# A change to a kernel

A Trainium2 kernel in Tile. Each change is traced through the code before it is run; then its result is given, and at the end why.

## The inputs

From the reference program:

~~~python
D_MODEL = 1024
BATCH = 1
SEQ = 2048
DEPTH = 1
CHUNK = 64
N_MIXERS = 3
PLE_DIM = 256
D_FF = 4 * D_MODEL
NORM_EPS = 1e-6
SSM_GROUP = 16
SSM_GROUPS = D_MODEL // SSM_GROUP
SSM_STATE = 64
DT_MIN = 1e-3
DT_MAX = 1e-1
CONV_WIDTH = 3
FOX_HEAD_DIM = 64
FOX_HEADS = D_MODEL // FOX_HEAD_DIM
Q_BLOCK = 128
N_SSM_LAYERS = len(range(0, DEPTH, N_MIXERS))
N_CONV_LAYERS = len(range(1, DEPTH, N_MIXERS))
N_FOX_LAYERS = len(range(2, DEPTH, N_MIXERS))
kernel_name = "interleaved_s5_shortconv_fox_trunk"
_drawn_inputs = setup_inputs
def setup_inputs(seed: int = 0) -> dict:
    key = jax.random.key(seed)
    ks = jax.random.split(key, 26)
    f32 = jnp.float32
    nrm = lambda k, shape, s: jax.random.normal(k, shape, f32) * s
    gain = lambda k, shape: 1.0 + 0.05 * jax.random.normal(k, shape, f32)
    ns, nc, nf = N_SSM_LAYERS, N_CONV_LAYERS, N_FOX_LAYERS
    G, P, H = SSM_GROUPS, SSM_STATE, SSM_GROUP
    lam_im_init = jnp.broadcast_to(jnp.arange(P, dtype=f32) * math.pi, (ns, G, P))
    return {
        "x": nrm(ks[0], (BATCH, SEQ, D_MODEL), 1.0),
        "p": nrm(ks[1], (DEPTH, BATCH, SEQ, PLE_DIM), 1.0),
        "norm_mix": gain(ks[2], (DEPTH, D_MODEL)),
        "norm_ffn": gain(ks[3], (DEPTH, D_MODEL)),
        "norm_ple": gain(ks[4], (DEPTH, D_MODEL)),
        "norm_final": gain(ks[5], (D_MODEL,)),
        "ssm_lam_re": -0.5 + 0.01 * jax.random.normal(ks[6], (ns, G, P), f32),
        "ssm_lam_im": lam_im_init + 0.01 * jax.random.normal(ks[7], (ns, G, P), f32),
        "ssm_log_dt": jax.random.uniform(ks[8], (ns, G), f32, math.log(DT_MIN), math.log(DT_MAX)),
        "ssm_b_re": nrm(ks[9], (ns, G, P, H), (2 * H) ** -0.5),
        "ssm_b_im": nrm(ks[10], (ns, G, P, H), (2 * H) ** -0.5),
        "ssm_c_re": nrm(ks[11], (ns, G, H, P), (2 * P) ** -0.5),
        "ssm_c_im": nrm(ks[12], (ns, G, H, P), (2 * P) ** -0.5),
        "ssm_d": nrm(ks[13], (ns, D_MODEL), 1.0),
        "ssm_w_glu": nrm(ks[14], (ns, D_MODEL, 2 * D_MODEL), D_MODEL ** -0.5),
        "conv_w_in": nrm(ks[15], (nc, D_MODEL, 3 * D_MODEL), D_MODEL ** -0.5),
        "conv_w": nrm(ks[16], (nc, CONV_WIDTH, D_MODEL), CONV_WIDTH ** -0.5),
        "conv_w_out": nrm(ks[17], (nc, D_MODEL, D_MODEL), D_MODEL ** -0.5),
        "fox_w_in": nrm(ks[18], (nf, D_MODEL, 3 * D_MODEL + FOX_HEADS), D_MODEL ** -0.5),
        "fox_b_f": 3.0 + 0.5 * jax.random.normal(ks[19], (nf, FOX_HEADS), f32),
        "fox_w_out": nrm(ks[20], (nf, D_MODEL, D_MODEL), D_MODEL ** -0.5),
        "mlp_w1": nrm(ks[21], (DEPTH, D_MODEL, D_FF), D_MODEL ** -0.5),
        "mlp_w2": nrm(ks[22], (DEPTH, D_FF, D_MODEL), D_FF ** -0.5),
        "ple_w": nrm(ks[23], (DEPTH, PLE_DIM, D_MODEL), PLE_DIM ** -0.5),
        "ple_gate_w": nrm(ks[24], (DEPTH, D_MODEL, D_MODEL), D_MODEL ** -0.5),
    }
def setup_inputs(seed=0):
    import zlib
    import numpy as np
    out = dict(_drawn_inputs(seed))
    spreads = {}
    factors = {'norm_mix': 2.73,
     'norm_ple': 26.102,
     'ssm_lam_re': 64.0,
     'ssm_log_dt': 2.669,
     'ssm_b_re': 10.042,
     'ssm_b_im': 9.838,
     'ssm_c_re': 3.74,
     'ssm_c_im': 10.011}
    for name, (base, spread) in spreads.items():
        noise = np.random.default_rng([zlib.crc32(name.encode()), seed]).standard_normal(out[name].shape)
        drawn = base * np.exp(spread * noise) if base else spread * noise
        out[name] = __import__('jax').numpy.asarray(drawn.astype(out[name].dtype))
    for name, factor in factors.items():
        out[name] = (out[name] * factor).astype(out[name].dtype)
    return out
~~~

## The kernel

This version passes the check below. Parts that the changes do not touch are left out, as marked.

~~~python
import math
from contextlib import ExitStack
import concourse.bass as bass
import concourse.tile as tile
from concourse import mybir
from concourse.masks import make_identity
from concourse._compat import with_exitstack
F32 = mybir.dt.float32
F32R = mybir.dt.float32r
I32 = mybir.dt.int32
AF = mybir.ActivationFunctionType
ALU = mybir.AluOpType
PSUM = bass.MemoryType.PSUM
DRAM = bass.MemoryType.DRAM
P = 128
L = 2048
D = 1024
G = 64
H = 16
S = 64
T = 8
C = 128
HALF = T * C
KT = D // P
DFF = 4 * D
PLE = 256
EPS = 1e-6
NOCT = 8
MAGIC = 12582912.0
SHARED = ("xl", "xn", "ym")
MANUAL = {mybir.EngineType.PE, mybir.EngineType.DVE, mybir.EngineType.Pool, mybir.EngineType.Activation}
# ... lines 32 to 55 left out
):
    nc = tc.nc
    pe, dve, act, pool, sp = nc.tensor, nc.vector, nc.scalar, nc.gpsimd, nc.sync
    xv = x[0].rearrange("(b c t) d -> b c t d", b=2, t=T)
    ov = out[0].rearrange("(b c t) d -> b c t d", b=2, t=T)
    pv = p[0, 0].rearrange("(b c t) d -> b c t d", b=2, t=T)
    def tt(o, a, b, op):
        return dve.tensor_tensor(out=o, in0=a, in1=b, op=op)
    def mul(o, a, b):
        return tt(o, a, b, ALU.mult)
    def add(o, a, b):
        return tt(o, a, b, ALU.add)
    def sub(o, a, b):
        return tt(o, a, b, ALU.subtract)
    def ts(o, a, s1, op0, s2=None, op1=None):
        if s2 is None:
            return dve.tensor_scalar(out=o, in0=a, scalar1=s1, scalar2=None, op0=op0)
        return dve.tensor_scalar(out=o, in0=a, scalar1=s1, scalar2=s2, op0=op0, op1=op1)
    def stt(o, a, s, b, op0, op1):
        return dve.scalar_tensor_tensor(out=o, in0=a, scalar=s, in1=b, op0=op0, op1=op1)
    def f32(ap):
        return ap.bitcast(F32)
    const = ctx.enter_context(tc.tile_pool(name="const", bufs=1))
    small = ctx.enter_context(tc.tile_pool(name="small", bufs=2))
    actp = ctx.enter_context(tc.tile_pool(name="actp", bufs=32))
    ps_tp = ctx.enter_context(tc.tile_pool(name="ps_tp", bufs=2, space=PSUM))
    ps_s5 = ctx.enter_context(tc.tile_pool(name="ps_s5", bufs=2, space=PSUM))
    sums0 = ExitStack()
    ps_x = sums0.enter_context(tc.tile_pool(name="ps_x", bufs=2, space=PSUM))
    ps_mm = None
    wp = ctx.enter_context(tc.tile_pool(name="wp", bufs=11, side="right"))
    dram = ctx.enter_context(tc.tile_pool(name="dram", bufs=1, space=DRAM))
    w_d = dram.tile([NOCT, P, 8 * P], F32, name="w_d")
    v_d = dram.tile([NOCT, P, 8 * P], F32, name="v_d")
    k_d = dram.tile([G, H, 15 * H], F32, name="k_d")
    y_d = dram.tile([KT, P, T, C], F32, name="y_d")
    pp_d = dram.tile([2, T, P, D], F32, name="pp_d")
    ident = const.tile([P, P], F32, name="ident")
    make_identity(nc, ident)
    al = const.tile([P, 8, NOCT, 2, 2, 4], F32, name="al")
    carry = const.tile([P, 2, 32], F32, name="carry")
    dve.memset(carry, 0.0)
    g_ffn = const.tile([P, KT], F32, name="g_ffn")
    g_ple = const.tile([P, KT], F32, name="g_ple")
    def rstd_steps(ss, n, name, res):
        v = small.tile([P, T], F32, tag="rs_v", name=f"v_{name}")[:, :n]
        ts(v, ss, 1.0 / D, ALU.mult, EPS, ALU.add)
        yield
        h = small.tile([P, T], I32, tag="rs_h", name=f"h_{name}")[:, :n]
        ts(h, v.bitcast(I32), 1, ALU.logical_shift_right)
        yield
        hf = small.tile([P, T], F32, tag="rs_f", name=f"hf_{name}")[:, :n]
        dve.tensor_copy(out=hf, in_=h)
        yield
        yi = small.tile([P, T], I32, tag="rs_i", name=f"yi_{name}")[:, :n]
# ... lines 111 to 113 left out
        for k in range(3):
            q = small.tile([P, T], F32, tag="rs_q", name=f"q{k}_{name}")[:, :n]
# ... lines 116 to 119 left out
            y2 = small.tile([P, T], F32, tag=f"rs_y{k}", name=f"y{k}_{name}", bufs=4 if k == 2 else 2)[:, :n]
# ... lines 121 to 125 left out
    def rstd_of(ss, n, name):
        res = []
        for _ in rstd_steps(ss, n, name, res):
            pass
        return res[0]
    def stat_loads(hb):
        tiles = []
        for t in range(T):
            for k in range(2):
                tl = actp.tile([P, 512], F32, tag="act", name=f"xld_{hb}_{t}_{k}")
                sp.dma_start(out=tl, in_=xv[hb, :, t, k * 512:(k + 1) * 512])
                tiles.append((t, k, tl))
        return tiles
    def stat_squares(hb, tiles, ss=None):
        if ss is None:
            ss = small.tile([P, 2, T], F32, tag="ss", name=f"ss_{hb}", bufs=1)
        for t, k, tl in tiles:
            act.activation(tl, tl, AF.Square, accum_out=ss[:, k, t:t + 1])
        return ss
    def stat_steps(hb, ss, res):
        s1 = small.tile([P, T], F32, tag="s1", name=f"s1_{hb}")
        add(s1, ss[:, 0], ss[:, 1])
        yield
        yield from rstd_steps(s1[:, :], T, f"x{hb}", res)
    s5 = ExitStack()
    par = s5.enter_context(tc.tile_pool(name="par", bufs=1, side="right"))
    tmp = ExitStack()
    pr0 = tmp.enter_context(tc.tile_pool(name="pr0", bufs=1, side="right"))
    ldt = pr0.tile([P, G], F32, name="ldt")
    sp.dma_start(out=ldt, in_=log_dt[0].partition_broadcast(P))
    lamn = pr0.tile([G, 2, 2, S], F32, name="lamn")
    for d in range(2):
        sp.dma_start(out=lamn[:, 0, d], in_=lam_re[0])
        sp.dma_start(out=lamn[:, 1, d], in_=lam_im[0])
    bn = [pr0.tile([G, S, H], F32, name=f"bn{i}") for i in range(2)]
    cn = [pr0.tile([G, H, S], F32, name=f"cn{i}") for i in range(2)]
    gmix = pr0.tile([G, H], F32, name="gmix")
    sp.dma_start(out=gmix, in_=norm_mix[0].rearrange("(g h) -> g h", h=H))
    for i, b in enumerate((b_re, b_im)):
        sp.dma_start(out=bn[i], in_=b[0])
        pool.tensor_tensor(out=bn[i], in0=bn[i], in1=gmix[:].unsqueeze(1).broadcast_to([G, S, H]), op=ALU.mult)
    for i, c in enumerate((c_re, c_im)):
        sp.dma_start(out=cn[i], in_=c[0])
    dn = pr0.tile([H, 2, 4, 32], F32, name="dn")
    pool.memset(dn, 0.0)
    sp.dma_start(out=dn[:, 0, :, 0:H], in_=d_skip[0].rearrange("(j q h) -> j q h", q=4, h=H))
    sp.dma_start(out=dn[:, 1, :, 0:H], in_=norm_mix[0].rearrange("(j q h) -> j q h", q=4, h=H))
    gn = pr0.tile([KT, 2, P], F32, name="gn")
    sp.dma_start(out=gn[:, 0], in_=norm_ffn[0].rearrange("(k q) -> k q", q=P))
    sp.dma_start(out=gn[:, 1], in_=norm_ple[0].rearrange("(k q) -> k q", q=P))
    xs0 = stat_loads(0)
    sgn = pr0.tile([P, 1], F32, name="sgn")
    pool.memset(sgn[0:S], 1.0)
    pool.memset(sgn[S:P], -1.0)
    zpad = pr0.tile([P, KT, 7 * H], F32, name="zpad")
# ... lines 181 to 183 left out
    def ptile(name, shape=(P, G), dt=F32):
        return pr0.tile(list(shape), dt, name=name)
    startup = ExitStack()
    startup.enter_context(tc.manual_schedule(engines={mybir.EngineType.Activation}))
    tpl = ps_tp.tile([P, 2, G], F32, tag="tp", name="tp_lam")
# ... lines 189 to 194 left out
    z1 = par.tile([P, G + 1, H], F32, name="z1")
    z2 = par.tile([P, G, H], F32, name="z2")
    y1 = par.tile([P, G, H], F32, name="y1")
    y2 = par.tile([P, G, H], F32, name="y2")
    def turned(above, below, hh, nm, pool_=None, tag="s5"):
        if pool_ is None:
            ps = ps_x.tile([P, 2, 8, G], F32, tag="x", name=f"bc_{nm}_{hh}")[:, 0]
        else:
            ps = pool_.tile([P, 8, G], F32, tag=tag, name=f"bc_{nm}_{hh}")
        for h in range(8):
            for half, src in enumerate((above, below)):
                if half:
                    pe.matmul(ps[S:P, h], src(hh * 8 + h), ident[0:G, 0:G], start=True, stop=True)
                else:
                    pe.transpose(out=ps[0:S, h], in_=src(hh * 8 + h), identity=ident[0:G, 0:G])
        return ps[:, :].rearrange("p h g -> p g h")
# ... lines 211 to 286 left out
    pw_r = par.tile([P, 9, G], F32, name="pw_r")
    pw_i = par.tile([P, 9, G], F32, name="pw_i")
# ... lines 289 to 319 left out
    zt = pr0.tile([P, G, H], F32, name="zt")
# ... lines 321 to 328 left out
    tps = ps_tp.tile([P, 64], F32, tag="tp", name="tp_small")
# ... lines 330 to 343 left out
    dg = par.tile([P, H, H], F32, name="dg")
# ... lines 345 to 349 left out
    for lo, n in ((1, 1), (2, 2), (4, 4)):
        q1 = pr0.tile([P, 4, G], F32, tag="q1", name=f"q1_{lo}", bufs=2)[:, :n]
        q2 = pr0.tile([P, 4, G], F32, tag="q2", name=f"q2_{lo}", bufs=2)[:, :n]
        q3 = pr0.tile([P, 4, G], F32, tag="q3", name=f"q3_{lo}", bufs=2)[:, :n]
        q4 = pr0.tile([P, 4, G], F32, tag="q4", name=f"q4_{lo}", bufs=2)[:, :n]
# ... lines 355 to 363 left out
    sq = small.tile([P, 2, NOCT, 4], F32, name="sq", bufs=1)
# ... lines 365 to 371 left out
    def decay_steps():
        for k in range(7):
            re, im = al[:, k, :, 0, 0], al[:, k, :, 1, 0]
            mul(sq[:, 0], re, re)
            yield
            mul(sq[:, 1], im, im)
            yield
            ri = al[:, k + 1, :, 1, 1]
            mul(ri, re, im)
            yield
            tt(al[:, k + 1, :, 0], sq[:, 0].unsqueeze(2).broadcast_to([P, NOCT, 2, 4]),
               sq[:, 1].unsqueeze(2).broadcast_to([P, NOCT, 2, 4]), ALU.subtract)
            yield
            for r_ in range(2):
                ts(al[:, k + 1, :, 1, r_], ri, 2.0 - 4 * r_, ALU.mult)
                yield
    startup.close()
    tmp.close()
    beside = []
    def tick(n=None):
        for _ in range(n or TICK):
            if beside:
                g = beside.pop(0)
                if next(g, StopIteration) is not StopIteration:
                    beside.append(g)
    W_DVE, V_DVE = (0, 1), (0, 2, 4, 6)
    TICK = 4
    class Octet:
        def __init__(self, o, hb, sb, nb, rstd, sink):
            self.o, self.hb, self.sb, self.nb, self.rstd, self.sink = o, hb, sb, nb, rstd, sink
            self.g0, self.nm = 8 * o, f"{hb}_{o}"
        def tile(self, name, shape, tag=None):
            tag = tag or name
            if self.hb == 0 and tag in SHARED:
                return wp.tile(list(shape), F32, tag="w", name=f"{name}_{self.nm}")
            return self.sb.tile(list(shape), F32, tag=tag, name=f"{name}_{self.nm}", bufs=self.nb.get(tag, 1))
        def load(self):
            self.xl = self.tile("xl", (P, T, P))
            sp.dma_start(out=self.xl, in_=xv[self.hb, :, :, self.o * P:(self.o + 1) * P])
        def norm(self, by_dve=False):
            o, xl = self.o, self.xl
            self.xn = self.tile("xn", (P, 8, T, H))
            for t in range(T):
                o_, i_, r_ = self.xn[:, :, t], xl[:, t].rearrange("p (g h) -> p g h", h=H), self.rstd[0][:, t:t + 1]
                if by_dve:
                    ts(o_, i_, r_, ALU.mult)
                else:
                    act.activation(o_, i_, AF.Copy, scale=r_)
            if self.hb:
                self.wm = self.tile("wm", (P, 8, P))
                sp.dma_start(out=self.wm[:].rearrange("p g m -> p (g m)"), in_=w_d[o])
        def turn(self):
            self.u = self.tile("u", (P, 8, C))
            for k in range(2):
                ps = ps_tp.tile([P, 4, C], F32, tag="tp", name=f"tpu_{self.nm}_{k}")
                for j in range(4):
                    pe.transpose(out=ps[:, j], in_=self.xn[:, 4 * k + j].rearrange("p t h -> p (t h)"),
                                 identity=ident)
                act.copy(self.u[:, 4 * k:4 * k + 4], ps)
        def powers(self, pw, sl):
            return pw[:, sl, self.g0:self.g0 + 8].rearrange("p k g -> p g k").unsqueeze(3).broadcast_to([P, 8, 8, H])
        def spread(self, z):
            return z[:, self.g0:self.g0 + 8].unsqueeze(2).broadcast_to([P, 8, 8, H])
        def outer(self, name, sl, za, zb, on_pool):
            eng = pool if on_pool else dve
            a_ = self.tile(name, (P, 8, 8, H))
            n = 4 if on_pool else 8
            for j in range(0, 8, n):
                js = slice(j, j + n)
                b_ = self.tile(f"{name}b{j}", (P, n, 8, H), tag="pa" if on_pool else "tm")
# ... lines 442 to 448 left out
            return a_
        def make_w(self):
            self.gm = self.outer("gm", slice(7, None, -1), z1, z2, self.o not in W_DVE)
        def turn_w(self):
            self.wm = self.gm[:].rearrange("p g s h -> p g (s h)")
            for k in range(2):
                ps = ps_tp.tile([P, 4, P], F32, tag="tp", name=f"tpw_{self.nm}_{k}")
                for j in range(4):
                    pe.transpose(out=ps[:, j], in_=self.gm[:, 4 * k + j].rearrange("p s h -> p (s h)"), identity=ident)
                act.copy(self.wm[:, 4 * k:4 * k + 4], ps)
            sp.dma_start(out=w_d[self.o], in_=self.wm.rearrange("p g m -> p (g m)"))
        def make_v(self):
            o, g0 = self.o, self.g0
            if self.hb:
                self.vm = self.tile("vm", (P, 8, 8, H))
                sp.dma_start(out=self.vm[:].rearrange("p g k h -> p (g k h)"), in_=v_d[o])
            else:
                self.vm = self.outer("vm", slice(1, 9), y1, y2, o not in V_DVE)
                sp.dma_start(out=v_d[o], in_=self.vm[:].rearrange("p g k h -> p (g k h)"))
        def make_k(self):
            kp = ps_s5.tile([P, 2, P], F32, tag="s5", name=f"kp_{self.nm}")
# ... lines 470 to 479 left out
            if self.o % 2 == 0:
                self.kt = self.sb.tile([P, 4, P], F32, tag="kt", name=f"kt_{self.nm}", bufs=1)
# ... lines 482 to 485 left out
        def place_k(self):
            o, g0 = self.o, self.g0
            if self.hb == 0:
# ... lines 489 to 494 left out
                mm = self.sb.tile([P, 16, P], F32, tag="mm", name=f"mm_{self.nm}", bufs=1)
                a.mm, self.mm = mm[:, 0:8], mm[:, 8:16]
            else:
                n = 8
                mm = self.mm = self.tile("mm", (P, 8, P))
# ... lines 500 to 503 left out
        def sums(self):
            if self.hb == 0:
                self.xs = ps_x.tile([P, 2, 4, C], F32, tag="x", name=f"xs_{self.nm}")
# ... lines 507 to 512 left out
            self.xs = self.tile("xs", (P, 2, 4, C))
            for e in range(2):
                ps = ps_s5.tile([P, 4, C], F32, tag="s5", name=f"s{e}_{self.nm}")
# ... lines 516 to 519 left out
        def scan(self):
            xs, o, i0 = self.xs, self.o, 4 * self.o
            tm = self.tile("tm", (P, 16 * (C // 2)))
            def amul(k, src, n):
                t_ = tm[:, :16 * n].rearrange("p (a n) -> p a n", n=n)
                a_ = al[:, k, o].rearrange("p a r i -> p (a r i)").unsqueeze(2).broadcast_to([P, 16, n])
                s_ = src.rearrange("p r i c -> p (r i) c").unsqueeze(1).broadcast_to([P, 2, 8, n])
                mul(t_, a_, s_)
                t4 = tm[:, :16 * n].rearrange("p (a r i n) -> p a r i n", a=2, r=2, i=4)
                return t4[:, 0], t4[:, 1, ::-1]
            for k in range(6 if self.hb else 7):
                l = 1 << k
                t1, t2 = amul(k, xs[:, :, :, l - 1::2 * l], C // (2 * l))
                yield
                dst = xs[:, :, :, 2 * l - 1::2 * l]
                add(dst, dst, t1)
                yield
                add(dst, dst, t2)
                yield
            cr = carry[:, :, i0:i0 + 4].unsqueeze(3)
            if self.hb == 0:
                for k in range(5, -1, -1):
                    l = 1 << k
                    t1, t2 = amul(k, xs[:, :, :, 2 * l - 1:C - 1:2 * l], C // (2 * l) - 1)
                    yield
                    dst = xs[:, :, :, 3 * l - 1::2 * l]
                    add(dst, dst, t1)
                    yield
                    add(dst, dst, t2)
                    yield
                return
            self.es = es = self.tile("es", (P, 2, 4, C))
            e0 = es[:, :, :, 0:1]
            pool.tensor_copy(out=e0, in_=cr)
            for k in range(6, -1, -1):
                l = 1 << k
                t1, t2 = amul(k, es[:, :, :, 0::2 * l], C // (2 * l))
                yield
                dst = es[:, :, :, l::2 * l]
                add(dst, t1, xs[:, :, :, l - 1::2 * l])
                yield
                add(dst, dst, t2)
                yield
        def stack(self):
            xs = self.xs
            if self.hb:
                dd = xs[:].rearrange("p r i c -> p (r i c)").rearrange("p (i e c) -> p i e c", i=4, e=2)
                for e in range(2):
                    for c in range(2):
                        act.copy(dd[c * S:(c + 1) * S, :, e], self.es[e * S:(e + 1) * S, c])
                self.dd = [dd[:, i, e] for i in range(4) for e in range(2)]
                return
            dd = [self.tile(f"dd{e}", (P, 4, C)) for e in range(2)]
            copy = (lambda o_, i_: dve.tensor_copy(out=o_, in_=i_)) if self.o % 2 else act.copy
            for e in range(2):
                (dve if self.o % 2 else pool).memset(dd[e][:, :, 0:1], 0.0)
                for c in range(2):
                    copy(dd[e][c * S:(c + 1) * S, :, 1:], xs[e * S:(e + 1) * S, c, :, 0:C - 1])
            copy(carry[:, :, 4 * self.o:4 * self.o + 4].unsqueeze(3), xs[:, :, :, C - 1:C])
            self.dd = [dd[e][:, i] for i in range(4) for e in range(2)]
        def outs(self):
            self.ym = self.tile("ym", (P, T, P), tag="xn" if self.hb else "ym")
            for k in range(2):
                ps = ps_s5.tile([P, 4, T, H], F32, tag="s5", name=f"y_{self.nm}_{k}")
                for j in range(4):
                    gl = 4 * k + j
                    o_ = ps[:, j].rearrange("p t h -> p (t h)")
                    pe.matmul(out=o_, lhsT=self.dd[gl], rhs=self.vm[:, gl].rearrange("p k h -> p (k h)"),
                              start=True, stop=False)
                    pe.matmul(out=o_, lhsT=self.u[:, gl], rhs=self.mm[:, gl], start=False, stop=True)
                act.activation(self.ym[:, :, 64 * k:64 * k + 64].rearrange("p t (g h) -> p g t h", h=H), ps,
                               AF.Gelu_apprx_tanh)
        def back(self):
            for k in range(2):
                ps = ps_tp.tile([P, 4, C], F32, tag="tp", name=f"tpy_{self.nm}_{k}")
                for j in range(4):
                    pe.transpose(out=ps[:, j], in_=self.ym[:, 4 * k + j], identity=ident)
                self.sink(self.o, k, ps[:].rearrange("p t c -> p (t c)"))
        def outs_turned(self):
            ym = self.tile("ym", (P, 8, C), tag="xn")
            for k in range(2):
                ps = ps_mm.tile([P, 4, C], F32, tag="mm", name=f"y_{self.nm}_{k}")
                for j in range(4):
                    gl = 4 * k + j
                    pe.matmul(out=ps[:, j], lhsT=self.vm[:, gl].rearrange("p k h -> p (k h)"), rhs=self.dd[gl],
                              start=True, stop=False)
                    pe.matmul(out=ps[:, j], lhsT=self.mm[:, gl], rhs=self.u[:, gl], start=False, stop=True)
                act.activation(ym[:, 4 * k:4 * k + 4], ps, AF.Gelu_apprx_tanh)
            yv = y_d[self.o].rearrange("(g h) t c -> t h g c", h=H)
            for t in range(T):
                pool.dma_start(out=yv[t], in_=ym[t * H:(t + 1) * H])
    def together(gens, *at):
        gens, n, at = list(gens), 0, list(at)
        while gens:
            gens = [g for g in gens if next(g, StopIteration) is not StopIteration]
            n += 1
            while at and at[0][0] <= n:
                at.pop(0)[1]()
    ah, al_ = {}, {}
    def new_act(kt, th, nm):
        ah[kt, th] = actp.tile([P, 512], F32R, tag="act", name=f"ah_{nm}_{kt}_{th}")
        al_[kt, th] = actp.tile([P, 512], F32R, tag="act", name=f"al_{nm}_{kt}_{th}")
        return ah[kt, th], al_[kt, th]
    def split(h_, l_, src):
        act.copy(h_, src)
        sub(l_, src, f32(h_))
    lows = []
    def sink0(kt, th, ps):
        h_, l_ = new_act(kt, th, "y0")
        act.copy(h_, ps)
        lows.append(lambda: sub(l_[:], ps, f32(h_[:])))
    def low(n):
        for _ in range(min(n, len(lows))):
            lows.pop(0)()
    class Ple:
        wh, wl, raw = {}, {}, {}
        def __init__(self, hb, th):
            self.hb, self.th, self.nm = hb, th, f"{hb}_{th}"
            self.last = (hb, th) == (1, 1)
        @classmethod
        def load_weights(cls):
            for k in range(2):
                for dh in range(2):
                    cls.raw[k, dh] = actp.tile([P, 512], F32, tag="act", name=f"plw_{k}_{dh}")
                    sp.dma_start(out=cls.raw[k, dh], in_=ple_w[0, k * P:(k + 1) * P, dh * 512:(dh + 1) * 512])
        @classmethod
        def weights(cls):
            for i, raw in cls.raw.items():
                cls.wh[i] = actp.tile([P, 512], F32R, tag="act", name="plwh_%d_%d" % i)
                cls.wl[i] = actp.tile([P, 512], F32R, tag="act", name="plwl_%d_%d" % i)
                act.copy(cls.wh[i], raw)
        @classmethod
        def weights_rest(cls):
            for i, raw in cls.raw.items():
                pool.tensor_tensor(out=cls.wl[i], in0=raw, in1=f32(cls.wh[i][:]), op=ALU.subtract)
        def tiles(self, name, dt=F32):
            if self.last:
                t = wp.tile([P, 2, 512], dt, tag="w", name=f"{name}_{self.nm}")
                return [t[:, k] for k in range(2)]
            return [actp.tile([P, 512], dt, tag="act", name=f"{name}_{self.nm}_{k}")[:] for k in range(2)]
        def load(self):
            self.pl = [t.rearrange("p (a b) -> p a b", a=2) for t in self.tiles("pl")]
            for j in range(2):
                sp.dma_start(out=self.pl[j], in_=pv[self.hb, :, 4 * self.th + 2 * j:4 * self.th + 2 * j + 2])
        def turn(self, early=False):
            self.h = self.tiles("ph", F32R)
            self.ps = []
            for k in range(2):
                ps = (ps_s5 if early else ps_tp).tile([P, 4, C], F32, tag="s5" if early else "tp", name=f"tpp_{self.nm}_{k}")
                for t in range(4):
                    pe.transpose(out=ps[:, t], in_=self.pl[t // 2][:, t % 2, k * P:(k + 1) * P], identity=ident)
                pf = ps[:].rearrange("p t c -> p (t c)")
                act.copy(self.h[k], pf)
                self.ps.append(pf)
        def rest(self):
            self.lo = self.tiles("plo", F32R)
            for k in range(2):
                sub(self.lo[k], self.ps[k], f32(self.h[k]))
        def product(self, t, dh):
            wh, wl = self.wh, self.wl
            cs_ = slice(t * C, t * C + C)
            if dh == 0:
                self.po = wp.tile([P, 2, 512], F32, tag="w", name=f"po_{self.nm}_{t}")
            ps = ps_s5.tile([P, 512], F32, tag="s5", name=f"pp_{self.nm}_{t}_{dh}")
            for k in range(2):
                pe.matmul(out=ps, lhsT=self.h[k][:, cs_], rhs=wh[k, dh], start=k == 0, stop=False)
                pe.matmul(out=ps, lhsT=self.h[k][:, cs_], rhs=wl[k, dh], start=False, stop=False)
                pe.matmul(out=ps, lhsT=self.lo[k][:, cs_], rhs=wh[k, dh], start=False, stop=k == 1)
            act.copy(self.po[:, dh], ps)
            if dh:
                pool.dma_start(out=pp_d[self.hb, 4 * self.th + t], in_=self.po[:].rearrange("p a b -> p (a b)"))
    wv = w_glu[0].rearrange("(k q) (s m) -> k q s m", q=P, s=2)
    EARLY = 5
    early = {}
    def early_load():
        for k in range(0, EARLY, 2):
            raw = wp.tile([P, 2, 512], F32, tag="w", name=f"raw_e{k}")
            for i in range(min(2, EARLY - k)):
                sp.dma_start(out=raw[:, i].rearrange("p (a b) -> p a b", a=2), in_=wv[k + i, :, :, 0:256])
                early["raw", k + i] = raw[:, i]
    def early_high():
        for k in range(EARLY):
            w_ = wp.tile([P, 2, 512], F32R, tag="w", name=f"w_glu_0_0_{k}")
            act.copy(w_[:, 0], early["raw", k])
            early["w", k] = w_[:, 0], w_[:, 1]
    def early_low():
        for k in range(EARLY):
            h_, l_ = early["w", k]
            sub(l_, early["raw", k], f32(h_))
            yield
    def early_product(t, which):
        if ("ps", t) not in early:
            early["ps", t] = ps_mm.tile([P, 2, 256], F32, tag="mm", name=f"glu_0_0_{t}")
        pf = early["ps", t][:].rearrange("p s m -> p (s m)")
        cs_ = slice(t * C, t * C + C)
        for k in range(EARLY):
            wh, wl = early["w", k]
            for i in which:
                lhs = al_[k, 0] if i == 2 else ah[k, 0]
                pe.matmul(out=pf, lhsT=lhs[:, cs_], rhs=wl if i == 1 else wh, start=k == 0 and i == 0, stop=False)
    sp0 = s5.enter_context(tc.tile_pool(name="s5p", bufs=1, side="right"))
    nb0 = dict(u=4, vm=4, dd0=2, dd1=2, gm=3, tm=2)
    NP = NOCT // 2
    PLAN0 = [
        (1, [("make_k", 0), ("make_k", 1), ("norm", 2), ("turn_w", 2), ("some", 2), ("fill", 1), ("norm", 3),
             ("make_v", 3), ("make_w", 4), ("lpl", 2)]),
        (9, [("rest", 1), ("place_k", 1), ("turn_w", 3), ("some", 2),
              ("turn", 2), ("some", 1), ("turn", 3), ("load", 4), ("load", 5), ("some", 3)]),
    ]
    PLAN1 = [
        (1, [("outs", -2), ("outs", -1), ("norm", 2), ("make_k", 0), ("make_k", 1), ("turn_w", 2),
             ("some", 1), ("turn", 2), ("norm", 3), ("some", 1), ("turn_w", 3), ("some", 1), ("turn", 3), ("some", 1),
             ("fill", None), ("some", 2), ("make_v", 3), ("make_w", 4)]),
        (24, [("place_k", 1), ("lpl", 3), ("load", 4), ("load", 5)]),
        (33, [("rest", None), ("back", -2), ("some", 2)]),
        (38, [("low", 1)]), (39, [("low", 1), ("back", -1)]),
    ]
    PLAN2 = [
        (1, [("outs", -2), ("outs", -1), ("make_k", 0), ("make_k", 1), ("some", 2), ("square", 2), ("back", -2), ("some", 2), ("square", 2)]),
        (24, [("place_k", 1)]),
        (27, [("low", 1)]), (28, [("low", 1), ("some", 1), ("back", -1), ("some", 2), ("square", 2)]),
        (38, [("low", 1)]), (39, [("low", 1), ("some", 8), ("square", 2)]),
    ]
    PLE_TURN = {0: (0, 1), 1: (2,), 2: (3,)}
    ples = [Ple(j // 2, j % 2) for j in range(4)]
    with tc.manual_schedule(engines=MANUAL):
        rs0, rs1, s1 = [], [], []
        octs = [Octet(o, 0, sp0, nb0, rs0, sink0) for o in range(NOCT)]
        pairs = [octs[2 * k:2 * k + 2] for k in range(NP)]
        def each(k, *names):
            if 0 <= k < NP:
                for name in names:
                    for q in pairs[k]:
                        getattr(q, name)()
        todo = []
        def some(n):
            for _ in range(min(n, len(todo))):
                q, t, dh = todo.pop(0)
                q.product(t, dh)
        def do(what, i=None):
            if what == "some":
                some(i)
            elif what == "square":
                square(i)
            elif what == "low":
                low(i)
            elif what == "lpl":
                if i < len(ples) and not hasattr(ples[i], "pl"):
                    ples[i].load()
            elif what == "fill":
                ples[i].turn()
            elif what == "rest":
                ples[i].rest()
                todo.extend((ples[i], t, dh) for t in range(4) for dh in range(2))
            else:
                getattr(octs[i], what)()
        each(0, "load")
        beside.append(decay_steps())
        a, b = pairs[0]
        octs[2].make_w()
        octs[1].make_v()
        a.make_w()
        a.turn_w()
        Ple.load_weights()
        for j in PLE_TURN[0]:
            ples[j].load()
        beside.insert(0, stat_steps(0, ss0, rs0))
        while len(beside) > 1:
            tick(1)
        b.norm(True)
        a.norm()
        ples[0].turn(True)
        a.turn()
        a.sums()
        b.make_w()
        b.turn_w()
        b.turn()
        b.sums()
        while beside:
            tick(1)
        a.make_v()
        do("rest", 0)
        each(1, "load")
        Ple.weights()
        Ple.weights_rest()
        octs[3].make_w()
        def late_squares():
            s1.append(small.tile([P, T], F32, tag="s1", name="s1_1"))
            for t in range(T):
                tl = wp.tile([P, D], F32, tag="w", name=f"xld_1_{t}")
                pool.dma_start(out=tl, in_=xv[1, :, t])
                act.activation(tl, tl, AF.Square, accum_out=s1[0][:, t:t + 1])
                yield
        squares = late_squares()
        def square(n=1):
            for _ in range(n):
                next(squares, None)
        for k in range(NP):
            a, b = 2 * k, 2 * k + 1
            if k == 0:
                plan0 = PLAN0
            elif k < NP - 1:
                plan0 = PLAN1
            else:
                plan0 = PLAN2
            at = [(n, lambda w=w, i=i: do(w, a + i if w not in ("some", "square", "low", "lpl", "fill", "rest") else
                                          k + 1 if i is None else i))
                  for n, acts in plan0 for w, i in acts
                  if not (w in ("load", "make_w", "make_v") and a + i >= NOCT)]
            if k == NP - 1:
                at += [(25, early_load), (36, early_high)]
            together((q.scan() for q in pairs[k]), *sorted(at, key=lambda t: t[0]))
            octs[a].stack()
            if k < NP - 1:
                octs[a + 2].sums()
            octs[b].stack()
            if k < NP - 1:
                octs[a + 2].make_v()
                low(2)
                octs[a + 3].sums()
                if a + 5 < NOCT:
                    octs[a + 5].make_w()
        a, b = pairs[-1]
        sums0.close()
        ps_mm = ctx.enter_context(tc.tile_pool(name="ps_mm", bufs=4, space=PSUM))
        early_product(0, (0, 2))
        a.outs()
        b.outs()
        early_product(1, (0, 2))
        together([rstd_steps(s1[0][:, :], T, "x1", rs1), early_low()])
        a.back()
        low(2)
        early_product(2, (0, 2))
        b.back()
        low(2)
        early_product(3, (0, 2))
        for t in range(4):
            early_product(t, (1,))
    s5.close()
    xp = ctx.enter_context(tc.tile_pool(name="xp", bufs=8, reuse_waits="tile"))
    rawp = ctx.enter_context(tc.tile_pool(name="rawp", bufs=5, side="right", reuse_waits="tile"))
    xt = {}
    def load_x(hb):
        for t in range(T):
            xt[hb, t] = xp.tile([P, D], F32, tag="x", name=f"x{hb}_{t}")
            sp.dma_start(out=xt[hb, t], in_=xv[hb, :, t])
    tmps, aps = [], []
    def tmp_tile(nm, n=512):
        pool_, width = tmps[-1]
        return pool_.tile([P, width], F32, tag="t", name=nm, bufs=3)[:, :n]
    def weight(srcs, nm, parts=None):
        raw = rawp.tile([P, 512], F32, tag="raw", name=f"raw_{nm}")
        w = 512 // len(srcs)
        for i, src in enumerate(srcs):
            sp.dma_start(out=raw[:, i * w:(i + 1) * w] if len(src.shape) == 2
                         else raw[:].rearrange("p (a b) -> p a b", a=src.shape[1]), in_=src)
        if parts is None:
            w_ = wp.tile([P, 2, 512], F32R, tag="w", name=f"w_{nm}")
            parts = w_[:, 0], w_[:, 1]
        split(*parts, raw)
        return parts
    def mm3(ps, lh, ll, rh, rl, first, last):
        pe.matmul(out=ps, lhsT=lh, rhs=rh, start=first, stop=False)
        pe.matmul(out=ps, lhsT=lh, rhs=rl, start=False, stop=False)
        pe.matmul(out=ps, lhsT=ll, rhs=rh, start=False, stop=last)
    def half_rstd(hb, th, nm):
        ss = small.tile([P, 2, 4], F32, tag="ss2", name=f"ss_{nm}")
        for t in range(4):
            for k in range(2):
                junk = tmp_tile(f"jk_{nm}_{t}_{k}")
                act.activation(junk, xt[hb, 4 * th + t][:, k * 512:(k + 1) * 512], AF.Square,
                               accum_out=ss[:, k, t:t + 1])
        s1 = small.tile([P, 4], F32, tag="ss1", name=f"s1_{nm}")
        add(s1, ss[:, 0], ss[:, 1])
        return rstd_of(s1[:, :], 4, nm)
    def transposed(hb, th, gain, nm, ks=range(KT)):
        for k in ks:
            ps = ps_tp.tile([P, 4, C], F32, tag="tp", name=f"tpx_{nm}_{k}_{th}")
            for t in range(4):
                pe.transpose(out=ps[:, t], in_=xt[hb, 4 * th + t][:, k * P:(k + 1) * P], identity=ident)
            h_, l_ = new_act(k, th, nm)
            pf = ps[:].rearrange("p t c -> p (t c)")
            act.activation(h_, pf, AF.Copy, scale=gain[:, k:k + 1])
            stt(l_, pf, gain[:, k:k + 1], f32(h_[:]), ALU.mult, ALU.subtract)
    AHEAD = {4: (0, 1), 5: (2, 3), 6: (4, 5), 7: (6, 7)}
    FIRST = 1
    def glu(hb, between, mid=lambda: None):
        def piece(blk, k):
            parts = None
            if hb and blk == 0 and k >= 3:
                parts = [aps[0].tile([P, 512], F32R, tag="at", name=f"w{c}_glu_{k}")[:] for c in range(2)]
            return weight([wv[k, :, :, blk * 256:blk * 256 + 256]], f"glu_{hb}_{blk}_{k}", parts)
        def finish_step(blk, t, ps):
            sg_ = tmp_tile(f"sg_{hb}_{blk}_{t}", 256)
            act.activation(sg_, ps[:, 1], AF.Tanh, scale=0.5)
            m_ = tmp_tile(f"gm_{hb}_{blk}_{t}", 256)
            stt(m_, sg_, 1.0, ps[:, 0], ALU.add, ALU.mult)
            xd = xt[hb, t][:, blk * 256:blk * 256 + 256]
            stt(xd, m_, 0.5, xd, ALU.mult, ALU.add)
# ... lines 919 to 923 left out
        def products(blk, t, upto):
            ps, done = begun.pop((blk, t), (None, 0))
            if ps is None:
                ps = ps_mm.tile([P, 2, 256], F32, tag="mm", name=f"glu_{hb}_{blk}_{t}")
            pf = ps[:].rearrange("p s m -> p (s m)")
            cs_ = slice((t % 4) * C, (t % 4) * C + C)
            for k in range(done, upto):
                mm3(pf, ah[k, t // 4][:, cs_], al_[k, t // 4][:, cs_], wt[k][0], wt[k][1], k == 0, k == KT - 1)
            begun[blk, t] = ps, upto
            return ps
# ... lines 934 to 945 left out
                def one():
                    if ks:
                        nxt.append(piece(blk + 1, ks.pop(0)))
# ... lines 949 to 955 left out
    def mlp(hb, ap_):
        transposed(hb, 1, g_ffn, f"f{hb}")
        rs2 = []
        NG = DFF // 256
        def scales():
            for th in range(2):
                r = half_rstd(hb, th, f"f{hb}_{th}")
                r2 = small.tile([P, 4], F32, tag="r2", name=f"r2_{hb}_{th}", bufs=4)
                mul(r2, r, r)
                rs2.append(r2)
        def up(g):
# ... lines 967 to 969 left out
            for th in range(2):
                for f in range(2):
                    ps = ps_mm.tile([P, 512], F32, tag="mm", name=f"up_{hb}_{g}_{f}_{th}")
# ... lines 973 to 976 left out
                    r = ap_.tile([P, 512], F32, tag="ra", name=f"r_{hb}_{g}_{f}_{th}", bufs=4)
                    act.activation(r, ps, AF.Relu)
                    a_ = ap_.tile([P, 512], F32, tag="ra", name=f"a_{hb}_{g}_{f}_{th}", bufs=4)
                    stt(a_, ps, 0.0, r, ALU.max, ALU.mult)
                    h_ = ap_.tile([P, 512], F32R, tag="at", name=f"ath_{hb}_{g}_{f}_{th}")
                    l_ = ap_.tile([P, 512], F32R, tag="at", name=f"atl_{hb}_{g}_{f}_{th}")
# ... lines 983 to 985 left out
        def down(g, at):
            wt = {(f, dh): weight([w2[0, g * 256 + f * P:g * 256 + (f + 1) * P, dh * 512:(dh + 1) * 512]],
                                  f"w2_{hb}_{g}_{f}_{dh}") for dh in range(2) for f in range(2)}
            for t in range(T):
                cs_ = slice((t % 4) * C, (t % 4) * C + C)
                for dh in range(2):
                    ps = ps_mm.tile([P, 512], F32, tag="mm", name=f"dn_{hb}_{g}_{t}_{dh}")
# ... lines 993 to 1005 left out
    def gate(hb, ap_):
        rs3 = []
        for th in range(2):
# ... lines 1009 to 1011 left out
            r2 = small.tile([P, 4], F32, tag="r2", name=f"r3_{hb}_{th}", bufs=4)
            ts(r2, r, 0.5, ALU.mult)
            rs3.append(r2)
        ss = small.tile([P, 3, T], F32, tag="ss3", name=f"ss_o{hb}")
        for dh in range(2):
            wt = [weight([gate_w[0, k * P:(k + 1) * P, dh * 512:(dh + 1) * 512]], f"gw_{hb}_{dh}_{k}")
                  for k in range(KT)]
            for t in range(T):
                cs_ = slice((t % 4) * C, (t % 4) * C + C)
                pp = ap_.tile([P, 512], F32, tag="at", name=f"ppl_{hb}_{dh}_{t}")
                sp.dma_start(out=pp, in_=pp_d[hb, t, :, dh * 512:(dh + 1) * 512])
                n = 2 if dh == 1 and t == T - 1 else 1
                for i in range(n):
                    sl = slice(i * 512 // n, (i + 1) * 512 // n)
                    ps = ps_mm.tile([P, 512 // n], F32, tag="mm", name=f"gt_{hb}_{dh}_{t}_{i}")
# ... lines 1027 to 1040 left out
    LAST = {1: 0, 3: 2, 5: 4, 7: 6}
    def finish(hb, t0, t1, ss):
        n = t1 - t0
        s1 = small.tile([P, 4], F32, tag="s13", name=f"s1_o{hb}_{t0}")[:, :n]
# ... lines 1045 to 1058 left out
    sp1 = sb1.enter_context(tc.tile_pool(name="s5q", bufs=1, reuse_waits="tile"))
# ... lines 1060 to 1063 left out
    EVERY = 4
    def scan_part(o, n, one):
        if not hasattr(o1[o], "gen"):
            o1[o].gen = o1[o].scan()
        for i in range(n):
            if next(o1[o].gen, StopIteration) is StopIteration:
                break
            if i % EVERY == EVERY - 1:
                one()
    for o in range(NOCT):
        b_ = 3 + 10 * o // 3
        for at_, ph_, what in ((b_ - 2, 1, "load"), (b_ - 1, 1, "norm"), (b_, 0, "turn"), (b_ + 1, 0, "sums"), (b_ + 1, 1, "make_v"),
                               (b_ + 1, 1, "place_k"), (b_ + 1, 1, 13), (b_ + 2, 1, 13), (b_ + 3, 1, 99),
                               (b_ + 3, 1, "stack"), (b_ + 5, 0, "outs_turned")):
            plan.setdefault((at_, ph_), []).append((o, what))
    step = [0]
    def mixer1(ph_, one=lambda: None):
        for o, what in sorted(plan.get((step[0], ph_), []), key=lambda a: a[1] != "norm"):
            if isinstance(what, int):
                scan_part(o, what, one)
            else:
                getattr(o1[o], what)()
        step[0] += ph_
# ... lines 1087 to 1091 left out
    tmps[-1] = ctx.enter_context(tc.tile_pool(name="tp_", bufs=3, reuse_waits="tile")), 512
    ap_ = ctx.enter_context(tc.tile_pool(name="ap_", bufs=16, reuse_waits="tile"))
    aps.append(ap_)
    g_fin = ap_.tile([P, D], F32, name="g_fin", bufs=1)
    sp.dma_start(out=g_fin, in_=norm_final.partition_broadcast(P))
    mlp(0, ap_)
    gate(0, ap_)
    def load_y(th):
        for k in range(KT):
            raw = rawp.tile([P, 512], F32, tag="raw", name=f"raw_y_{k}_{th}")
            sp.dma_start(out=raw[:].rearrange("p (t c) -> p t c", c=C), in_=y_d[k][:, 4 * th:4 * th + 4])
            h_, l_ = new_act(k, th, "y1")
            split(h_[:], l_[:], raw)
    load_y(0)
    def rest_of_half():
        load_y(1)
        load_x(1)
# ... lines 1109 to 1111 left out
_INS = ['x', 'p', 'norm_mix', 'norm_ffn', 'norm_ple', 'norm_final', 'ssm_lam_re', 'ssm_lam_im',
        'ssm_log_dt', 'ssm_b_re', 'ssm_b_im', 'ssm_c_re', 'ssm_c_im', 'ssm_d', 'ssm_w_glu',
        'mlp_w1', 'mlp_w2', 'ple_w', 'ple_gate_w']
_OUTS = [((1, 2048, 1024), 'float32')]
def kernel(**inputs):
# ... lines 1117 to 1123 left out
    for name in _INS:
        a = _np.ascontiguousarray(inputs[name])
        arrays[f"in_{name}_dram"] = a
        args.append(nc.dram_tensor(f"in_{name}_dram", a.shape, _mybir.dt.from_np(a.dtype), kind="ExternalInput").ap())
    for i, (shape, dtype) in enumerate(_OUTS):
        dt = _mybir.dt.from_np(_np.dtype(dtype))
        args.append(nc.dram_tensor(f"out_{i}_dram", shape, dt, kind="ExternalOutput").ap())
# ... lines 1131 to 1135 left out
~~~

## The check

Each version is built for the chip and then run in the instruction-level simulator with its race detector on. The run must end, and the outputs must be finite and agree with the reference within bounds. A version can fail by a data race, a semaphore race, a deadlock, NaN or inf, wrong values, a read of memory that it has not written, or a refusal by the build. The simulator fills memory that was never written with NaN and refuses most reads of bytes that still belong to an earlier tile. Tile gives a tile its slot at its first write; tiles of one tag take their slots in the order in which the code first writes them, while other ready work may be reordered; a deadlock over slots is found when the kernel is built. The race detector takes semaphore waits and drains, with what follows from them, as order. Queue order serves between TensorE's matmuls and transposes, except in the row-tile case below; on another engine it does not order a compute instruction's write after an earlier compute instruction's read, whatever the distance. It also counts as data races, when nothing orders them, two engines on one PSUM bank and 32-partition quadrant, reads included; two matmuls from different row tiles of one tiling mode into one bank and quadrant; and two Pool instructions in which different Q7 cores both read or both write the same 16 partitions, the cores being counted from each operand's start partition. A wait on an engine's compute instruction covers its earlier compute instructions. Most reads of SBUF or PSUM bytes last written under another tensor's name are refused, padding included.

## Change 1, to the kernel above

~~~diff
--- before.py
+++ after.py
@@ -589,9 +589,9 @@
                     pe.matmul(out=o_, lhsT=self.u[:, gl], rhs=self.mm[:, gl], start=False, stop=True)
                 act.activation(self.ym[:, :, 64 * k:64 * k + 64].rearrange("p t (g h) -> p g t h", h=H), ps,
                                AF.Gelu_apprx_tanh)
-        def back(self):
+        def back(self, s5_=False):
             for k in range(2):
-                ps = ps_tp.tile([P, 4, C], F32, tag="tp", name=f"tpy_{self.nm}_{k}")
+                ps = (ps_s5 if s5_ else ps_tp).tile([P, 4, C], F32, tag="s5" if s5_ else "tp", name=f"tpy_{self.nm}_{k}")
                 for j in range(4):
                     pe.transpose(out=ps[:, j], in_=self.ym[:, 4 * k + j], identity=ident)
                 self.sink(self.o, k, ps[:].rearrange("p t c -> p (t c)"))
@@ -721,24 +721,24 @@
     nb0 = dict(u=4, vm=4, dd0=2, dd1=2, gm=3, tm=2)
     NP = NOCT // 2
     PLAN0 = [
-        (1, [("make_k", 0), ("make_k", 1), ("norm", 2), ("turn_w", 2), ("some", 2), ("fill", 1), ("norm", 3),
-             ("make_v", 3), ("make_w", 4), ("lpl", 2)]),
-        (9, [("rest", 1), ("place_k", 1), ("turn_w", 3), ("some", 2),
-              ("turn", 2), ("some", 1), ("turn", 3), ("load", 4), ("load", 5), ("some", 3)]),
+        (1, [("make_k", 0), ("make_k", 1), ("norm", 2), ("turn_w", 2), ("some", 1), ("turn", 2), ("some", 1), ("fill", 1), ("norm", 3),
+             ("some", 2), ("make_v", 3), ("make_w", 4), ("lpl", 2)]),
+        (10, [("place_k", 1), ("load", 4), ("load", 5), ("sql", 2)]),
+        (16, [("rest", 1), ("turn_w", 3), ("some", 1), ("turn", 3), ("some", 3)]),
     ]
     PLAN1 = [
-        (1, [("outs", -2), ("outs", -1), ("norm", 2), ("make_k", 0), ("make_k", 1), ("turn_w", 2),
+        (1, [("rest", -1), ("outs", -2), ("outs", -1), ("norm", 2), ("make_k", 0), ("make_k", 1), ("turn_w", 2),
              ("some", 1), ("turn", 2), ("norm", 3), ("some", 1), ("turn_w", 3), ("some", 1), ("turn", 3), ("some", 1),
-             ("fill", None), ("some", 2), ("make_v", 3), ("make_w", 4)]),
-        (24, [("place_k", 1), ("lpl", 3), ("load", 4), ("load", 5)]),
-        (33, [("rest", None), ("back", -2), ("some", 2)]),
-        (38, [("low", 1)]), (39, [("low", 1), ("back", -1)]),
+             ("back", -2), ("square", 2), ("some", 2), ("make_v", 3), ("make_w", 4)]),
+        (24, [("place_k", 1), ("lpl", 3), ("load", 4), ("load", 5), ("sql", 2)]),
+        (38, [("low", 1)]), (39, [("low", 1), ("fill", -1), ("some", 2), ("back2", -1)]),
     ]
     PLAN2 = [
-        (1, [("outs", -2), ("outs", -1), ("make_k", 0), ("make_k", 1), ("some", 2), ("square", 2), ("back", -2), ("some", 2), ("square", 2)]),
+        (1, [("rest", -1), ("outs", -2), ("outs", -1), ("make_k", 0), ("make_k", 1), ("some", 2), ("back", -2), ("square", 2),
+             ("some", 2), ("back2", -1), ("some", 4)]),
         (24, [("place_k", 1)]),
-        (27, [("low", 1)]), (28, [("low", 1), ("some", 1), ("back", -1), ("some", 2), ("square", 2)]),
-        (38, [("low", 1)]), (39, [("low", 1), ("some", 8), ("square", 2)]),
+        (28, [("low", 1), ("glu", 1)]), (29, [("low", 1)]),
+        (38, [("low", 1)]), (39, [("low", 1), ("glu", 0)]),
     ]
     PLE_TURN = {0: (0, 1), 1: (2,), 2: (3,)}
     ples = [Ple(j // 2, j % 2) for j in range(4)]
@@ -763,6 +763,12 @@
                 square(i)
             elif what == "low":
                 low(i)
+            elif what == "sql":
+                square_load(i)
+            elif what == "back2":
+                octs[i].back(True)
+            elif what == "glu":
+                early_load() if i else early_high()
             elif what == "lpl":
                 if i < len(ples) and not hasattr(ples[i], "pl"):
                     ples[i].load()
@@ -774,15 +780,17 @@
             else:
                 getattr(octs[i], what)()
         each(0, "load")
+        Ple.load_weights()
+        for j in PLE_TURN[0]:
+            ples[j].load()
+        Ple.weights()
         beside.append(decay_steps())
         a, b = pairs[0]
         octs[2].make_w()
+        Ple.weights_rest()
         octs[1].make_v()
         a.make_w()
         a.turn_w()
-        Ple.load_weights()
-        for j in PLE_TURN[0]:
-            ples[j].load()
         beside.insert(0, stat_steps(0, ss0, rs0))
         while len(beside) > 1:
             tick(1)
@@ -800,20 +808,19 @@
         a.make_v()
         do("rest", 0)
         each(1, "load")
-        Ple.weights()
-        Ple.weights_rest()
         octs[3].make_w()
-        def late_squares():
-            s1.append(small.tile([P, T], F32, tag="s1", name="s1_1"))
-            for t in range(T):
-                tl = wp.tile([P, D], F32, tag="w", name=f"xld_1_{t}")
-                pool.dma_start(out=tl, in_=xv[1, :, t])
-                act.activation(tl, tl, AF.Square, accum_out=s1[0][:, t:t + 1])
-                yield
-        squares = late_squares()
-        def square(n=1):
+        s1.append(small.tile([P, T], F32, tag="s1", name="s1_1"))
+        xq = []
+        def square_load(n):
+            for t in range(len(xq), len(xq) + n):
+                xq.append(wp.tile([P, D], F32, tag="w", name=f"xld_1_{t}"))
+                sp.dma_start(out=xq[t], in_=xv[1, :, t])
+                squares.append(t)
+        squares = []
+        def square(n):
             for _ in range(n):
-                next(squares, None)
+                t = squares.pop(0)
+                act.activation(xq[t], xq[t], AF.Square, accum_out=s1[0][:, t:t + 1])
         for k in range(NP):
             a, b = 2 * k, 2 * k + 1
             if k == 0:
@@ -822,12 +829,10 @@
                 plan0 = PLAN1
             else:
                 plan0 = PLAN2
-            at = [(n, lambda w=w, i=i: do(w, a + i if w not in ("some", "square", "low", "lpl", "fill", "rest") else
-                                          k + 1 if i is None else i))
+            at = [(n, lambda w=w, i=i: do(w, a + i if w not in ("some", "square", "low", "lpl", "fill", "rest", "sql", "glu") else
+                                          k + (w == "fill") if i == -1 else i))
                   for n, acts in plan0 for w, i in acts
-                  if not (w in ("load", "make_w", "make_v") and a + i >= NOCT)]
-            if k == NP - 1:
-                at += [(25, early_load), (36, early_high)]
+                  if not (w in ("load", "make_w", "make_v") and a + i >= NOCT or w == "rest" and i == -1 and k < 2)]
             together((q.scan() for q in pairs[k]), *sorted(at, key=lambda t: t[0]))
             octs[a].stack()
             if k < NP - 1:
~~~

### Trace

1. The diff, hunk by hunk.
 - `back` gains `s5_`: its PSUM tile comes from `ps_s5`/"s5" instead of `ps_tp`/"tp".
 - `PLAN0`: `turn 2` earlier, `rest 1`, `turn_w 3`, `turn 3` at round 16, new `("sql", 2)` at round 10.
 - `PLAN1`: `rest -1` first, `back -2` and `square 2` in round 1, `sql 2` at 24, `fill -1` and `back2 -1` at 39.
 - `PLAN2`: `rest -1`, one `square 2`, `back2 -1`, `some 4`, then `glu 1` at 28 and `glu 0` at 39.
 - `do` learns `sql`, `back2`, `glu`.
 - Ple weights and their splits move to the front (tag "act").
 - `late_squares` becomes `square_load` (SP DMAs into wp tag "w") plus `square` (ACT, writes columns of `s1[0]`).
 - The index lambda and the filter change; the k = 3 extras go.

2. Indices. `k + (w == "fill") if i == -1 else i` applies to the listed words only. At k=1, `fill -1` gives 2; at k=2 it gives 3. `rest -1` gives k, dropped for k<2, so `ples[2].rest` runs at k=2 and `ples[3].rest` at k=3, each after its turn. `ples[1]` gets its turn and its `rest` in `PLAN0`. `back2` is absent from the list, so it receives a + i: octets 1, 3, 5. The closures run inside `together` in the same trip, so late binding of k and a does no harm.

3. Early Ple weights: does tag "act" (32 slots) hold? `xs0` is 16 tiles, raw weights 4, `pl` of two Ples 4, then wh 4 and wl 4: 32, without counting any release. `weights_rest` reads raw and `wh`, both written by code before it. That Pool instruction is an SBUF operation, which is legal for the engine.

4. `ps_tp` (2 slots) across `fill` and `rest`. At k=0, `fill 1` takes both slots in round 1; after it come `norm`, `some`, `make_v`, `make_w`, `lpl`, and at 10 `place_k`, loads and `sql`. Its subtracts in `rest 1` precede `turn_w 3` at 16. At k=1, `back -2` takes both; its lows run at 38 and 39, and `fill` follows them. `fill` at 39 is freed by `rest -1`, first in the next trip, before any `turn_w`. No printed line between needs a tp slot. `place_k` is partly left out and no PSUM use is assumed.

5. `ps_s5` after `back2`. At k=1 and 2, both slots stay held until `low(2)` after `stack`; the printed work between uses `ps_x`. At k=3, `back2` (octet 5) is followed by `some 4`, while its lows come at 38 and 39. Is this a cycle? The fifth product on PE waits for the subtract of octet 5, which needs PE transposes and ACT's `h_` copy, both issued before that product. DVE's scan needs only `xs`, `tm` and `al`, so DVE reaches round 38. PE and ACT stall, then go on. `place_k` rewrites `mm`, whose readers are the `outs` of octets 4 and 5, ahead of the stall.
 Lows number four (octets 4 and 5), popped at 28, 29, 38, 39 in that order.

6. "act" slots at that stall: weights 8 plus octets 0 to 5 at 4 each, 24, makes exactly 32. Are the tiles of Ple 2 gone? Todo counts: k=0 runs 1+1+2+1+3 = 8 products, k=1 runs 1+1+1+1+2+2 = 8, k=2 likewise 8, k=3 runs 2+2+4 = 8. Each Ple's eight finish in its trip, so `ph` and `plo` of Ple 2 are free. Ple 3 lives in wp. The `l_` of octet 5 finds the last slot, and the stall resolves.

7. wp "w" (11 slots). At k=0 round 10: `xn3`, `xl4`, `xl5`, `xld_1_0`, `xld_1_1`, a few `po`; fits. At k=1 round 24: `pl` of Ple 3, `xl6`, `xl7`, `xld_1_2`, `xld_1_3`, `ym1`, `po`; fits. At k=3: `ph`, `plo`, up to four `po`, three raw_e: 9; the five `w_glu` tiles wait for `po`, `ph`, `plo`, whose users come earlier on ACT and PE. Afterwards 3 + 5 + `ym6` + `ym7` = 10. No cycle appears.

8. `square` pops from a list: can it be empty? k=0: `sql 2` loads 0, 1. k=1: `square 2` pops 0, 1, then `sql 2` at 24 loads 2, 3. k=2: pops 2, 3, loads 4, 5. k=3: `square 2` pops 4, 5. No empty pop, and each DMA precedes its ACT read by code order, which Tile turns into a wait.

9. Are all T = 8 columns covered? `sql` occurs once in `PLAN0` and once in `PLAN1`, which is used for k=1 and k=2; `PLAN2` has none. That gives 2 + 2 + 2 = 6 loads. `square` occurs in `PLAN1` (twice over) and once in `PLAN2`: 6 squares, t = 0 to 5. The old `PLAN2` had four `square 2`, which made 8. The code after the loop (`sums0.close()`, `early_product`, `outs`) holds no `square`, and no hunk adds one there.
 So `act.activation(xq[t], xq[t], AF.Square, accum_out=s1[0][:, t:t + 1])` never runs for t = 6 and 7.

10. Who reads those columns? `together([rstd_steps(s1[0][:, :], T, "x1", rs1), early_low()])` calls `ts(v, ss, 1.0 / D, ALU.mult, EPS, ALU.add)` with n = 8, a DVE read of all eight columns. `s1[0]` is `small.tile([P, T], F32, tag="s1", name="s1_1")` with no memset. Tag "s1" has two slots; the printed earlier user is `s1_0` of `stat_steps`. Bytes 24 to 31 per partition of `s1_1` are therefore either untouched, filled with NaN, or left under the name of `s1_0`. Both cases are reads of bytes never written under this tile's name. The result would become the scales for the second half's tokens, so nothing masks it.

11. Races in the new accesses: `back2`'s PSUM bank is read by ACT, then by DVE in `low`. The Trainium skill's PSUM page says that two engines on one bank and quadrant collide, reads included; the subtract also reads `h_`, which ACT's copy writes, and that dependency orders the pair.

12. Weighing: the stalls and slot counts of steps 4 to 7 close. The missing squares for t = 6 and 7 hold on every schedule. The first consequence should be the DVE read of unwritten columns of `s1_1` in `rstd_steps`; NaN in the output would only be the downstream form. The forecast is a failure by an unwritten read.

Verdict before the run: it reads memory that it has not written, or goes out of bounds (chance of passing: 3 in 100).

### Result

The version read memory that it had not written, or went out of bounds.

~~~text
RuntimeError: Attempt to read data for sbuf tensor s1_1_809 (id: 166) accessed memory that's partially uninitialized
~~~

## Trying a fix

Steps 9 and 10 found this fault. The message's `s1_1_809` is the tile named `s1_1`, and "partially uninitialized" fits columns 6 and 7. The new `PLAN2` needs one further `sql 2` and `square 2`, placed before the read in `rstd_steps`.

~~~diff
--- before.py
+++ after.py
@@ -736,8 +736,8 @@
     PLAN2 = [
         (1, [("rest", -1), ("outs", -2), ("outs", -1), ("make_k", 0), ("make_k", 1), ("some", 2), ("back", -2), ("square", 2),
-             ("some", 2), ("back2", -1), ("some", 4)]),
+             ("sql", 2), ("some", 2), ("back2", -1), ("some", 4)]),
         (24, [("place_k", 1)]),
         (28, [("low", 1), ("glu", 1)]), (29, [("low", 1)]),
-        (38, [("low", 1)]), (39, [("low", 1), ("glu", 0)]),
+        (38, [("low", 1)]), (39, [("low", 1), ("square", 2), ("glu", 0)]),
     ]
     PLE_TURN = {0: (0, 1), 1: (2,), 2: (3,)}
~~~

Four `sql 2` and four `square 2` now fill all eight columns of `s1_1`. The risk is tag "w": `ph`, `plo`, four `po`, two late `xld` and three `raw_e` make exactly 11. The squares precede `early_high` on ACT, so the five `w_glu` tiles wait only on earlier work. DVE needs neither square within its scan. A second fault after the old stopping point remains possible, but a pass is likely. Chance of passing: 85 in 100.

The patched version passed the check.

The run confirms the count: the patched version passes, and it was not run on a chip. The fault is cured, since all eight columns now get their own sum of squares. Two squares stand at round 39 of `PLAN2`, as before the change, but now ahead of `early_high` on ACT. The total of 11 slots was not tested alone.

## Why change 1 failed

A tile filled column by column through `accum_out` holds only what its steps wrote, so the steps of all trips together must write every column that the reader takes. The rule comes from the code and from the message. Before the change, four `("square", 2)` in `PLAN2` drove all eight steps of `late_squares`, load and square together.

A chip would be harmed too (not run): `rstd_steps` would compute the norm scale for t = 6 and 7 of the second half from leftover bytes.

The trace in hindsight. Step 9 decided it, by setting six loads and six squares against T = 8, and step 10 followed the two missing columns to the reader that failed. The recounts of the deciding steps hold, as do eight products in each trip, 32 "act" slots at the stall, and `back2` on octets 1, 3 and 5. The slot and stall closures of steps 4 to 7 fit the patched version, which keeps those plans, adds one `sql 2` and one `square 2` at k=3, and passed without a deadlock. Step 4 leaned on `place_k`, partly left out, as it said; step 7 gave no totals for k=0 and k=1, and its 9 for k=3 becomes 11 with the two added tiles. Step 7 is also wrong to place the users of `po`, `ph` and `plo` on ACT and PE alone: the last reader of `po` is a DMA issued from Pool, and DVE writes `plo` in `rest`; both are issued before the `w_glu` copies, so its conclusion is not changed. Step 11's ordering met no complaint in the passing run.

To carry over. When a generator that walks all of a tile's columns is split into counted load and process steps spread over plans, add up both counts over all trips and compare them with the width that the later reader takes.
